# A change to a kernel

A Trainium2 kernel in raw Bass. Each change is traced through the code before it is run; then its result is given, and at the end why.

## The inputs

From the reference program:

~~~python
D_MODEL = 2048
BATCH = 1
SEQ = 256
DEPTH = 1
DEC_BATCH = 1
DEC_SEQ = 256
PAST_LEN = 128
RET_HEADS = 8
RET_DK = 128
RET_DV = 128
RET_QK = RET_HEADS * RET_DK
RET_WIDTH = RET_HEADS * RET_DV
CHUNK = 128
DIFF_HEADS = 8
DIFF_DQK = 64
DIFF_DV = 128
DIFF_QK = DIFF_HEADS * 2 * DIFF_DQK
DIFF_WIDTH = DIFF_HEADS * DIFF_DV
Q_BLOCK = 128
MIX_WIDTH = RET_WIDTH + DIFF_WIDTH
P_IN = 2 * RET_QK + 2 * RET_WIDTH + 2 * DIFF_QK + DIFF_WIDTH
PEER_HEADS = 8
PEER_NKEYS = 128
PEER_N = PEER_NKEYS * PEER_NKEYS
PEER_QDIM = 256
PEER_TOPK = 16
TOKEN_BLOCK = 128
EPS = 1e-6
kernel_name = "hybrid_retention_diffattn_peer_encoder"
_drawn_inputs = setup_inputs
def setup_inputs(seed: int = 0) -> dict:
    key = jax.random.key(seed)
    ks = jax.random.split(key, 32)
    f32 = jnp.float32
    nrm = lambda k, shape, s: jax.random.normal(k, shape, f32) * s
    base_logit = jnp.log(2.0 ** (5.0 + jnp.arange(RET_HEADS, dtype=f32)) - 1.0)
    return {
        "x_prompt": nrm(ks[0], (BATCH, SEQ, D_MODEL), 1.0),
        "x_sample": nrm(ks[1], (DEC_BATCH, DEC_SEQ, D_MODEL), 1.0),
        "c_prompt": nrm(ks[2], (BATCH, D_MODEL), 1.0),
        "c_sample": nrm(ks[3], (DEC_BATCH, D_MODEL), 1.0),
        "ada_w": nrm(ks[4], (DEPTH, D_MODEL, 6 * D_MODEL), 0.5 * D_MODEL ** -0.5),
        "ada_b": nrm(ks[5], (DEPTH, 6 * D_MODEL), 0.02),
        "mix_pre_w": 1.0 + nrm(ks[6], (DEPTH, D_MODEL), 0.02),
        "mix_post_w": 1.0 + nrm(ks[7], (DEPTH, D_MODEL), 0.02),
        "ffn_pre_w": 1.0 + nrm(ks[8], (DEPTH, D_MODEL), 0.02),
        "ffn_post_w": 1.0 + nrm(ks[9], (DEPTH, D_MODEL), 0.02),
        "w_in": nrm(ks[10], (DEPTH, D_MODEL, P_IN), D_MODEL ** -0.5),
        "w_out": nrm(ks[11], (DEPTH, MIX_WIDTH, D_MODEL), MIX_WIDTH ** -0.5),
        "ret_decay_fwd": base_logit[None] + nrm(ks[12], (DEPTH, RET_HEADS), 0.1),
        "ret_decay_bwd": base_logit[None] + nrm(ks[13], (DEPTH, RET_HEADS), 0.1),
        "ret_gn_w": 1.0 + nrm(ks[14], (DEPTH, RET_WIDTH), 0.02),
        "diff_lambda_q1": nrm(ks[15], (DEPTH, DIFF_DQK), 0.1),
        "diff_lambda_k1": nrm(ks[16], (DEPTH, DIFF_DQK), 0.1),
        "diff_lambda_q2": nrm(ks[17], (DEPTH, DIFF_DQK), 0.1),
        "diff_lambda_k2": nrm(ks[18], (DEPTH, DIFF_DQK), 0.1),
        "diff_subln_w": 1.0 + nrm(ks[19], (DEPTH, DIFF_DV), 0.02),
        "peer_w_query": nrm(ks[20], (DEPTH, D_MODEL, PEER_HEADS * PEER_QDIM), D_MODEL ** -0.5),
        "peer_sub_keys": nrm(ks[21], (DEPTH, PEER_HEADS, 2, PEER_NKEYS, PEER_QDIM // 2), (PEER_QDIM // 2) ** -0.5),
        "peer_u": nrm(ks[22], (DEPTH, PEER_N, D_MODEL), D_MODEL ** -0.5),
        "peer_v": nrm(ks[23], (DEPTH, PEER_N, D_MODEL), D_MODEL ** -0.5),
    }
def setup_inputs(seed=0):
    import zlib
    import numpy as np
    out = dict(_drawn_inputs(seed))
    spreads = {}
    factors = {'ffn_post_w': 8.0, 'ret_gn_w': 2.908}
    for name, (base, spread) in spreads.items():
        noise = np.random.default_rng([zlib.crc32(name.encode()), seed]).standard_normal(out[name].shape)
        drawn = base * np.exp(spread * noise) if base else spread * noise
        out[name] = __import__('jax').numpy.asarray(drawn.astype(out[name].dtype))
    for name, factor in factors.items():
        out[name] = (out[name] * factor).astype(out[name].dtype)
    return out
~~~

## The kernel

This version passes the check below. Parts that the changes do not touch are left out, as marked.

~~~python
import math
import numpy as np
P = 128
D = 2048
KD = D // P
SEQ = 256
GROUPS = 2
TPG = SEQ // P
NT = GROUPS * TPG
T = NT * P
HEADS = 8
DQK = 64
MODS = 6
NB = 512
ADA_BLOCKS = 2 * D // NB
LATE = 3 * KD
HEAD_COLS = LATE // 8
# ... lines 18 to 23 stand in the diff
LAM_INIT = 0.8 - 0.6 * math.exp(-0.3 * 0)
PEER_HEADS = 8
NKEYS = 128
TOPK = 16
SLOTS = PEER_HEADS * TOPK
WOC = 256
# ... lines 30 to 34 left out
ND = T - P - XT
# ... lines 36 to 40 left out
RAW = 3
# ... lines 42 to 74 left out
def build_program(nc, x, ct, c_rows, ada_w, ada_wt, ada_b, rows, w_t, w_v, w_o, w_q, keys_t, decay, lams, post1, pre2, post2,
# ... lines 76 to 80 left out
    ALU, ACT, AX = mybir.AluOpType, mybir.ActivationFunctionType, mybir.AxisListType.X
    ds = bass.ds
    with ExitStack() as ctx:
# ... lines 84 to 88 left out
        sizes = [NT * D, NT * D, NT * D, 14336]
        arena = sbuf("arena", [P, sum(sizes)])
        X0, H0, M0, W0 = (sum(sizes[:n]) for n in range(4))
        big_x, big_h, big_m, big_w = (arena[:, a:a + n] for a, n in zip((X0, H0, M0, W0), sizes))
        small = sbuf("small", [P, 11264])
        def placed(name, at, shape, dtype=f32):
            return nc.alloc_sbuf_tensor_at("sb_" + name, shape, dtype, offset=base + 4 * at)
        def rounded(name, at, shape):
            return placed(name, at, shape, f32r)
        ret_out = sbuf("ret_out", [P, 8 * P])
        tops = sbuf("tops", [P, PIECE])
# ... lines 100 to 105 stand in the diff
        w_raw = placed("w_raw", W0, [P, 2, WT])
        w_high = rounded("w_high", W0 + 2 * WT, [P, 2, WT])
        w_low = rounded("w_low", W0 + 4 * WT, [P, 2, WT])
        mix_out_sb = big_w[:, 6 * WT:6 * WT + 2 * T].rearrange("p (w t) -> p w t", w=2)
        o_sb = big_h[:, :].rearrange("p (t d) -> p t d", t=NT)
        mix_t = big_m[:, :].rearrange("p (k t) -> p k t", k=KD)
        def carver(arena):
            at = [0]
            def take(n):
                at[0] += n
                assert at[0] <= arena.shape[1], at[0]
                return arena[:, at[0] - n:at[0]]
            return take
        take = carver(small)
# ... lines 120 to 122 left out
        gate = take(NT * P).rearrange("p (t c) -> p t c", t=NT)
# ... lines 124 to 137 left out
        silu_r, silu_re = (small[0:GROUPS * KD, a:a + P] for a in (4096, 4096 + P))
        silu_b = big_x[:, 0:GROUPS * D].rearrange("p (g d) -> p g d", g=GROUPS)
        col_ring = big_x[:, GROUPS * D:GROUPS * D + 4 * PIECE].rearrange("p (r d) -> p r d", r=4)
# ... lines 141 to 148 stand in the diff
        raw_ring = placed("raw_ring", X0 + LOOP, [P, RAW, D])
        raw_lo = rounded("raw_lo", X0 + LOOP, [P, RAW, D])
        h2a = o_sb[:, 0, :]
# ... lines 152 to 165 left out
        take = carver(placed("route_a", at, [P, D // 2]))
# ... lines 167 to 172 left out
        take = carver(placed("kept", at, [P, 512]))
        eidx_a = take(SLOTS).bitcast(u32)
        gates_a = take(SLOTS)
        eidx_x = take(XSLOTS).bitcast(u32)
# ... lines 177 to 183 stand in the diff
        w_hi = rounded("w_hi", at, [P, S8 + 2, ND])
        w_lo = rounded("w_lo", at + (S8 + 2) * ND, [P, S8 + 2, ND])
        early_w = placed("early_w", at + (S8 + 2) * ND, [P, S8 + 2, ND])
        stage = [placed(f"stage{n}", a, [P, NKEYS, STAGE]) for n, a in enumerate((at, M0))]
        take = carver(placed("route_b", at, [P, 7 * D // 2]))
# ... lines 189 to 214 left out
        take = carver(tiny)
        ss_x = take(8)
        rstd_x = take(8)
        nt_a, nt_b, nt_y = take(8), take(8), take(8)
# ... lines 219 to 225 left out
        bn6 = take(NT * 6).rearrange("p (t s) -> p t s", t=NT)
        mv = take(NT * 2).rearrange("p (t s) -> p t s", t=NT)
# ... lines 228 to 233 stand in the diff
        dif_ss = take(4)
        sub_w = take(1)
        late_all = take(SLOTS)
        mod_cols = late_all[:, 0:GROUPS * LATE].rearrange("p (g c) -> p g c", g=GROUPS)
# ... lines 238 to 240 left out
        take = carver(ret_out)
# ... lines 242 to 248 stand in the diff
        def bank(i):
            return psum[:, i * NB:(i + 1) * NB]
        names = """consts rows_in x_in cols_in sumsq silu_e silu colsT cols_ev a1_cols lg_e lam_e lg_rdy
            silu_rows silu_out silu_in col_in0 col_in1 col_in2 col_in3 col_a col_used late_cols late_t late_row late_out bias_in silu_w gate2_cols gate2_t gate2_bias gate2_row gate2_out
# ... lines 253 to 259 stand in the diff
            gr_in0 gr_in1 gr_in2 gr_used hid_gelu hid_w fin_in last_in pick_x yt_done sq_done zs y y_out
            dve pool spare""".split()
        S = {n: semaphore("s_" + n) for n in names}
        block = ctx.enter_context(nc.Block())
        def wait(eng, name, value):
            if not isinstance(value, int) or value > 0:
                eng.wait_ge(S[name], value)
        def wait_alone(eng, name, value):
            wait(eng, name, value)
            eng.sem_inc(S["spare"], 1)
        PRE1, GN, SUB = 4 * KD, 5 * KD, 5 * KD + HEADS
# ... lines 271 to 274 left out
        def _(sp):
            sp.dma_start(silu_c, ct).then_inc(S["consts"], 16)
            sp.dma_start(silu_r, c_rows).then_inc(S["consts"], 16)
            sp.dma_start(ident[:, :], ident_c).then_inc(S["consts"], 16)
            sp.dma_start(iota[:, :], iota_c).then_inc(S["consts"], 16)
            sp.dma_start(lg_all, decay.partition_broadcast(P)).then_inc(S["rows_in"], 16)
            sp.dma_start(lam_in, lams.partition_broadcast(P)).then_inc(S["rows_in"], 16)
            sp.dma_start(cols_in[MOD_ROWS:MOD_ROWS + KD + HEADS + 1, :], rows).then_inc(S["cols_in"], 16)
            def ada_load(n, r):
                sp.dma_start(ada_ring[r], ada_w[ds(n, 1)].rearrange("a p k n -> p (a k) n")).then_inc(S[f"ada_in{r}"], 16)
                sp.dma_start(bias_rows[:, r, :], ada_b[:, ds(n * NB, NB)].partition_broadcast(GROUPS)).then_inc(S[f"ada_in{r}"], 16)
# ... lines 286 to 313 left out
            def col_load(h, n):
                if not (isinstance(h, int) and h == 0 and n < 4):
                    wait(sp, "col_used", h * PIECES + n - 3)
                sp.dma_start(col_ring[:, n % 4, :], ada_wt[ds(h * HEAD_COLS + n // 2, 1), :, n % 2, :].rearrange("a p k -> p (a k)"))\
                    .then_inc(S[f"col_in{n % 4}"], 16)
            def mix_store(a):
                sp.wait_ge(S["out_te"], 2 * a + 2)
                for w in range(2):
                    sp.dma_start(mix_d[w, ds(a, 1)].rearrange("a p t -> p (a t)"), mix_out_sb[:, w, :]).then_inc(S["mix_out"], 16)
            def head_loads(h, first=False, second=False, last=False):
                for n in range(8):
                    if n == 0 and not first:
                        wait(sp, "dif_sd", 4 * (h - 1))
                        sp.dma_start(alibi, alibi_c[ds(h - 1, 1)].rearrange("a p t k -> p (a t) k")).then_inc(S["alibi_in"], 16)
# ... lines 328 to 337 left out
                piece_load(0, n)
# ... lines 339 to 344 stand in the diff
            sp.wait_ge(S["silu_in"], 32)
            head_loads(0, first=True)
            head_loads(1, second=True)
            with sp.Fori(2, HEADS - 1) as h:
                head_loads(h)
# ... lines 350 to 411 stand in the diff
            def unit_load(k):
# ... lines 413 to 433 stand in the diff
            for n in range(6, 2 * PEER_HEADS):
                sp.wait_ge(S["q_mm"], n - 3)
                query_load(n)
# ... lines 437 to 502 left out
        def _(pe):
# ... lines 504 to 529 left out
            def split_products(b, parts, start, stop):
                (a_hi, a_lo), (b_hi, b_lo) = parts
                mm(b, a_hi, b_hi, start=start, stop=False)
                mm(b, a_hi, b_lo, start=False, stop=False)
                return mm(b, a_lo, b_hi, start=False, stop=stop)
# ... lines 535 to 558 left out
                    pe.sem_inc(S["proj"], 1)
            def ret_scores(a, g):
                wait(pe, "proj_ev", 8 * a + 2)
                wait(pe, "out_te", 2 * (a - 1) + g + 1)
                for s in range(TPG):
                    last = mm(bank(4 + g)[:, s * SEQ:(s + 1) * SEQ], k_t[:, (g * TPG + s) * P:(g * TPG + s + 1) * P],
                              q_t[:, g * SEQ:(g + 1) * SEQ], start=True, stop=True)
                last.then_inc(S["ret_s"], 1)
# ... lines 567 to 596 left out
            def dif_values(a, u):
# ... lines 598 to 607 left out
            def out_transposes(a, w):
# ... lines 609 to 617 left out
            def head_step(h, a):
# ... lines 619 to 643 left out
            head_step(0, None)
# ... lines 645 to 683 stand in the diff
                if n < 2:
# ... lines 685 to 692 left out
            def key_scores(hd):
                for m in range(2):
                    wait(pe, "q_ev", 2 * hd + m + 1)
                    wait(pe, "sc_dve", 2 * (hd - 2) + m + 1)
                    for t in range(NT):
# ... lines 698 to 704 stand in the diff
                if hd:
# ... lines 706 to 712 left out
            def up_product(k, b, i, place, r):
# ... lines 714 to 717 left out
                if i < 2 * KD:
                    kk, part = i // 2, h2_lo if i % 2 else h2_hi
# ... lines 720 to 725 left out
                kk = i - 2 * KD
# ... lines 727 to 807 left out
        def _(act):
# ... lines 809 to 831 left out
            def decay_exp(a):
                act.wait_ge(S["dlog"], a + 1)
                wait(act, "ret_pd", 2 * a)
                acti(decay_tab, decay_log, ACT.Exp).then_inc(S["dtab"], 1)
# ... lines 836 to 853 left out
            def soft_exp(a, u):
                wait(act, "dif_m", 4 * a + u // TPG * TPG + 2)
                for m in range(2):
                    last = acti(soft[:, u, m, :], soft[:, u, m, :], ACT.Exp, bias=nmax[:, u, m:m + 1],
                                accum_out=esum[:, u, m:m + 1])
                last.then_inc(S["dif_e"], 1)
            def attn_evacuate(a, u):
                wait(act, "dif_t", 4 * a + u + 1)
                wait(act, "dif_v", 4 * (a - 1) + u + 1)
                acti(attn_t[:, u, :, :], bank(4 + u % 2)[:, 0:SEQ].rearrange("p (s q) -> p s q", s=TPG), ACT.Copy)\
                    .then_inc(S["dif_te"], 1)
            def dif_square(a, u):
                wait(act, "dif_v", 4 * a + u + 1)
                acti(soft[:, u, 0, 0:P], bank(6 + u % 2)[:, 0:P], ACT.Square, accum_out=dif_ss[:, u:u + 1])\
                    .then_inc(S["dif_sq"], 1)
            def out_evacuate(a, w):
# ... lines 870 to 872 left out
                scale = sub_w if w else cols[:, ds(GN + a, 1)]
                acti(mix_out_sb[:, w, :], bank(4 + w), ACT.Copy, scale=scale).then_inc(S["out_te"], 1)
            def head_step(h, a, last=False):
# ... lines 876 to 914 left out
            head_step(0, None)
            head_step(1, 0)
# ... lines 917 to 968 stand in the diff
                acti(qt_sb[:, m, :], bank(m), ACT.Copy).then_inc(S["q_ev"], 1)
            def unit_high(k):
                wait(act, f"un_in{k % RAW}", 16 * (k // RAW + 1))
                wait(act, "un_half", k - 1)
                wait(act, "un_lo", k - 1)
                acti(raw_hi[:, k % 2, :], raw_ring[:, k % RAW, :], ACT.Copy).then_inc(S["un_hi"], 1)
            def up_gelu(k, b):
# ... lines 976 to 978 left out
                acti(kept(b) if b < EARLY else gelu_sb[:, b % 2, :], bank(b % 2)[:, 0:ND], ACT.Gelu).then_inc(S["gelu"], 1)
            def w_high_part(b):
                wait(act, "gated", b + 1)
                acti(w_hi[:, slot_of(b), :], kept(b) if b < EARLY else gelu_sb[:, b % 2, :], ACT.Copy).then_inc(S["w_hi"], 1)
# ... lines 983 to 1044 left out
        def _(dve):
            vec = nc.vector
            chain = [0]
            def link(ins):
                chain[0] += 1
                ins.then_inc(S["dve"], 1)
                dve.wait_ge(S["dve"], chain[0])
# ... lines 1052 to 1060 left out
            def rsqrt(link, out_, v, y, a):
                link(vec.tensor_scalar(a.bitcast(i32), v.bitcast(i32), 1, None, ALU.logical_shift_right))
                link(vec.tensor_scalar(y.bitcast(i32), a.bitcast(i32), -1.0, float(RSQRT_MAGIC), ALU.mult, ALU.add))
                for n in range(3):
                    link(vec.scalar_tensor_tensor(a, y, -0.5, y, ALU.mult, ALU.mult))
                    link(vec.scalar_tensor_tensor(a, a, 1.0, v, ALU.mult, ALU.mult))
                    link(vec.scalar_tensor_tensor(out_ if n == 2 else y, a, 1.5, y, ALU.add, ALU.mult))
# ... lines 1068 to 1141 left out
            def ret_decay(a, g, link):
                wait(dve, "ret_s", 2 * a + g + 1)
                wait(dve, "dtab", a + 1)
                wait(dve, "ret_v", 2 * (a - 1) + g + 1)
                for s in range(TPG):
                    last = vec.tensor_tensor(ret_p[:, g, s, :], bank(4 + g)[:, s * SEQ:(s + 1) * SEQ],
                                             decay_tab[:, P * (1 - s):P * (1 - s) + SEQ], ALU.mult)
                last.then_inc(S["ret_pd"], 1)
# ... lines 1150 to 1159 left out
            def dif_combine(a, u, link):
                wait(dve, "dif_e", 4 * a + u + 1)
                wait(dve, "dif_t", 4 * (a - 1) + u + 1)
                link(vec.reciprocal(coef[:, u, :], esum[:, u, :]))
                vec.tensor_scalar(coef[:, u, 1:2], coef[:, u, 1:2], lam[:, 0:1], None, ALU.mult)
                link(vec.tensor_scalar(attn[:, u, :], soft[:, u, 0, :], coef[:, u, 0:1], None, ALU.mult))
                vec.scalar_tensor_tensor(attn[:, u, :], soft[:, u, 1, :], coef[:, u, 1:2], attn[:, u, :], ALU.mult, ALU.add)\
                    .then_inc(S["dif_c"], 1)
# ... lines 1168 to 1196 left out
                vec.tensor_tensor(gate[:, t, :], e_g[:, t, :], bank(t)[:, P:2 * P], ALU.mult).then_inc(S["gate"], 1)
            def late_piece(n, w, silu, place, part, used):
# ... lines 1199 to 1204 left out
                vec.tensor_tensor_reduce(out=w, in0=w, in1=silu[1], scale=1.0, scalar=0.0, op0=ALU.mult, op1=ALU.add,
                                         accum_out=mod_part[:, half, 1, c:c + 1]).then_inc(S["col_used"], 1)
            def late_pieces(h, pieces):
                for n in pieces:
                    half, place = n % 2, n % 4
# ... lines 1210 to 1215 left out
            def head_step(h, a, link):
# ... lines 1217 to 1246 left out
            def plain(ins, alone=False):
# ... lines 1248 to 1252 left out
            with dve.Fori(2, HEADS) as h:
                c = Chain(chain[0] - 2 * PER_HEAD, h, PER_HEAD)
                head_step(h, h - 1, c)
# ... lines 1256 to 1311 stand in the diff
                link(last)
# ... lines 1313 to 1468 left out
            for t in range(NT):
# ... lines 1470 to 1474 left out
                wait(dve, "y", t - RAW + 1)
                vec.tensor_tensor(z, y, gate2_sb[t // TPG], ALU.mult).then_inc(S["zs"], 1)
# ... lines 1477 to 1479 left out
                vec.scalar_tensor_tensor(last_x[t], z, nt_y[:, 4 + t:5 + t], last_x[t], ALU.mult, ALU.add).then_inc(S["y"], 1)
        @block.gpsimd
        def _(pool):
            with pool.Fori(0, HEADS) as h:
                for n in range(8):
                    wait(pool, "w_high", 8 * h + n + 1)
# ... lines 1486 to 1496 stand in the diff
                ins.then_inc(S["pool"], 1)
                pool.wait_ge(S["pool"], steps[0])
# ... lines 1499 to 1573 left out
    mod_d = nc.dram_tensor("mod_scratch", (GROUPS, MODS * D), mybir.dt.float32).ap()
    silu_d = nc.dram_tensor("silu_scratch", (GROUPS, D), mybir.dt.float32).ap()
    mix_d = nc.dram_tensor("mix_scratch", (2, HEADS, P, T), mybir.dt.float32).ap()
    g_d = nc.dram_tensor("table_scratch", (NSTAGE, P, NKEYS * STAGE), mybir.dt.float32).ap()
    x1_d = nc.dram_tensor("x1_scratch", (T, D), mybir.dt.float32).ap()
# ... lines 1579 to 1581 left out
~~~

## The check

Each version is built for the chip and then run in the instruction-level simulator with its race detector on. The run must end, and the outputs must be finite and agree with the reference within bounds. A version can fail by a data race, a semaphore race, a deadlock, NaN or inf, wrong values, a read of memory that it has not written, or a refusal by the build. The simulator fills memory that was never written with NaN and refuses most reads of bytes that still belong to an earlier tile.

## Change 1, to the kernel above

~~~diff
--- before.py
+++ after.py
@@ -18,6 +18,7 @@
 PIECE = D // 2
 PIECES = 2 * HEAD_COLS
 LAST_PIECES = 2 * KD
+PER_BLOCK = 5
 WT = KD * P
 WV = KD // 4 * 3 * P
 EPS = 1e-6
@@ -100,6 +101,7 @@
         ident = sbuf("ident", [P, P])
         cols = sbuf("cols", [P, 96])
         tiny = sbuf("tiny", [P, 512])
+        SM = sum(sizes)
         x_sb = big_x[:, :].rearrange("p (t d) -> p t d", t=NT)
         h_hi = rounded("h_hi", H0, [P, KD, T])
         h_lo = rounded("h_lo", M0, [P, KD, T])
@@ -141,8 +143,17 @@
         ada_ring = [a.rearrange("p (k n) -> p k n", k=KD) for a in ada_ring]
         mix_hi = rounded("mix_hi", X0, [P, KD, T])
         mix_lo = rounded("mix_lo", M0, [P, KD, T])
-        post1_sb, pre2_sb = (small[:, i * D:(i + 1) * D] for i in (1, 2))
-        coefs = [[big_w[:, i * D:(i + 1) * D] for i in (4, 5, 6)], [small[:, 3 * D:4 * D], small[:, 4 * D:5 * D], big_w[:, 0:D]]]
+        post1_sb = small[:, 2 * D:3 * D]
+        gate1_sb = [small[:, (4 - g) * D:(5 - g) * D] for g in range(GROUPS)]
+        x_t = [placed(f"x_t{t}", SM + a, [P, D])[:, :] for t, a in enumerate((0, D, 2 * D, 5 * D))]
+        pre2_row, scale2_row0, shift2_row0, scale2_row1 = (big_x[:, n * D:(n + 1) * D] for n in (1, 2, 3, 0))
+        shift2_row1 = big_w[:, 0:D]
+        scale2_rows, shift2_rows = (scale2_row0, scale2_row1), (shift2_row0, shift2_row1)
+        take = carver(big_w[:, 6 * WT + 2 * T:6 * WT + 4 * T])
+        mod_bias, mod_late = take(P)[0:GROUPS * LATE, :], take(P)[0:GROUPS * LATE, :]
+        rows2 = take(P)[0:3 * KD, :]
+        diag = take(2 * P).rearrange("p (r c) -> p r c", r=2)
+        junk_o = mix_out_sb.rearrange("p w t -> p (w t)").rearrange("p (r c) -> p r c", c=WOC)
         h2_t = placed("h2_t", M0, [P, KD, T])
         LOOP = D
         h2x = placed("h2x", X0, [P, D])[:, :]
@@ -177,7 +188,6 @@
         gates_x = take(XSLOTS)
         hid_all = take(DOTS)
         pick_x = take(XT)
-        SM = sum(sizes)
         at = SM + D
         raw_hi = rounded("raw_hi", at, [P, 2, D])
         at += 2 * D
@@ -228,6 +238,8 @@
         nmax = take(4 * 2).rearrange("p (u m) -> p u m", u=4)
         esum = take(4 * 2).rearrange("p (u m) -> p u m", u=4)
         coef = take(4 * 2).rearrange("p (u m) -> p u m", u=4)
+        shift2_cols, scale2_cols = (cols[:, n * 2 * KD:(n + 1) * 2 * KD].rearrange("p (g k) -> p g k", g=GROUPS) for n in range(2))
+        ss_part = cols[:, 4 * KD:4 * KD + 4 * 8].rearrange("p (t b) -> p t b", t=NT)
         iota = sbuf("iota", [P, NKEYS])
         iota16 = iota[:, 0:TOPK]
         ss_out = take(4)
@@ -242,7 +254,6 @@
         ret_o = take(NT * P).rearrange("p (t c) -> p t c", t=NT)
         diff_o = take(NT * P).rearrange("p (t c) -> p t c", t=NT)
         products = tops[:, :]
-        mod_bias, mod_late = tops[0:GROUPS * LATE, 0:P], tops[0:GROUPS * LATE, P:2 * P]
         silu_w = [placed(f"silu_w{g}", a, [P, D])[:, :] for g, a in enumerate((SM, SM + 5 * D))]
         col_ring_w = placed("col_ring_w", SM + D, [P, 2, PIECE])
         psum = ctx.enter_context(nc.psum_tensor("ps_all", [P, 8 * NB], f32))
@@ -253,7 +264,7 @@
             ada_in0 ada_in1 ada_mm ada_row mod_out0 mod_out1 xs xtr h_tmp h_high h_low
             w_in0 w_in1 w_high w_low mix_out mix_in alibi_in proj proj_v proj_ev gate
             dlog dtab ret_s ret_pd ret_v ret_n dif_s dif_sd dif_m dif_e dif_c dif_t dif_te dif_v dif_sq dif_n out_t out_te
-            mix_hi mix_lo wo_half wo_mm wo_act wo_dve coef_in gate1_in shift2_in coef o_sq x1 x1_sq h2 h2tr h2tr_ev
+            mix_hi mix_lo mix_lo_p mod2 wo_half wo_mm wo_ev coef_in coef o_sq x2_in x1 x1_sq diag row_in h2 h2tr h2tr_ev h2tr_dv
             wq_a wq_b wq_in0 wq_in1 wq_in2 wq_in3 key_in q_mm q_ev sc_mm sc_dve route dec gl_in gl_exp
             h2_hi h2_lo g_fin bs_t bs_ev g_hot g_mm g_ev g_out0 g_out1 g_quarter0 g_quarter1 g_quarter2 g_quarter3
             x1_out h2x_in xe_in un_in0 un_in1 un_in2 un_hi un_lo un_half un_done g_in0 g_in1 gelu gated w_hi w_lo y_ev
@@ -339,6 +350,11 @@
             sp.wait_ge(S["cols_ev"], 1)
             sp.wait_ge(S["lg_rdy"], 1)
             sp.dma_start(dist, dist_c).then_inc(S["rows_in"], 16)
+            for g in range(GROUPS):
+                sp.dma_start(mod_bias[g * LATE:(g + 1) * LATE, :], ada_b[0, 2 * D:5 * D].rearrange("(c p) -> c p", p=P))\
+                    .then_inc(S["bias_in"], 16)
+            sp.dma_start(rows2[0:2 * KD, :], ada_b[0, 3 * D:5 * D].rearrange("(c p) -> c p", p=P)).then_inc(S["bias_in"], 16)
+            sp.dma_start(rows2[2 * KD:3 * KD, :], pre2[0].rearrange("(c p) -> c p", p=P)).then_inc(S["bias_in"], 16)
             sp.wait_ge(S["xtr"], KD)
             for g in range(GROUPS):
                 sp.dma_start(silu_b[:, g, :], silu_d[g:g + 1, :].partition_broadcast(P)).then_inc(S["silu_in"], 16)
@@ -350,62 +366,56 @@
             head_loads(HEADS - 1, last=True)
             sp.wait_ge(S["dif_sd"], 4 * (HEADS - 1))
             sp.dma_start(alibi, alibi_c[HEADS - 1]).then_inc(S["alibi_in"], 16)
-            mix_store(HEADS - 2)
             def wo_load(b, half):
                 wait(sp, "w_low", 8 * HEADS + 2 * b + half - 1)
                 sp.dma_start(w_raw[:, half, :], w_o[ds(b, 1), half].rearrange("a p k n -> p (a k n)")).then_inc(S[f"w_in{half}"], 16)
             for half in range(2):
                 wo_load(0, half)
+            mix_store(HEADS - 2)
             sp.wait_ge(S["proj"], 8 * HEADS)
-            def coef_load(g, n):
-                v = (2, 4, 3)[n]
-                return sp.dma_start(coefs[g][n], mod_d[g:g + 1, v * D:(v + 1) * D].partition_broadcast(P))
-            def mix_load(heads):
-                sp.wait_ge(S["mix_out"], 32 * heads.stop)
-                for w in range(2):
-                    sp.dma_start(mix_t[:, w * HEADS + heads.start:w * HEADS + heads.stop, :], mix_d[w, heads].rearrange("a p t -> p a t"))\
-                        .then_inc(S["mix_in"], 16)
-            mix_load(slice(0, HEADS - 1))
-            sp.wait_ge(S["col_used"], HEADS * PIECES)
-            for g in range(GROUPS):
-                sp.dma_start(mod_bias[g * LATE:(g + 1) * LATE, :], ada_b[0, 2 * D:5 * D].rearrange("(c p) -> c p", p=P))\
-                    .then_inc(S["bias_in"], 16)
-            mix_store(HEADS - 1)
-            mix_load(slice(HEADS - 1, HEADS))
+            sp.wait_ge(S["mix_out"], 32 * (HEADS - 1))
+            for w in range(2):
+                sp.dma_start(mix_t[:, w * HEADS:(w + 1) * HEADS - 1, :], mix_d[w, 0:HEADS - 1].rearrange("a p t -> p a t"))\
+                    .then_inc(S["mix_in"], 16)
             sp.wait_ge(S["late_row"], 1)
             for g in range(GROUPS):
                 sp.dma_start(mod_d[g, 2 * D:5 * D].rearrange("(c p) -> c p", p=P), mod_late[g * LATE:(g + 1) * LATE, :])\
                     .then_inc(S["late_out"], 16)
-            sp.wait_ge(S["late_out"], 32)
+            sp.wait_ge(S["late_out"], 16 * GROUPS)
+            def mod_row(dst, g, v, name):
+                sp.dma_start(dst, mod_d[g:g + 1, v * D:(v + 1) * D].partition_broadcast(P)).then_inc(S[name], 16)
             sp.wait_ge(S["out_te"], 2 * HEADS)
+            sp.dma_start(post1_sb, post1.partition_broadcast(P)).then_inc(S["coef_in"], 16)
+            for g in range(GROUPS):
+                mod_row(gate1_sb[g], g, 2, "coef_in")
             for g in range(GROUPS):
                 sp.dma_start(silu_w[g], silu_d[g:g + 1, :].partition_broadcast(P)).then_inc(S["silu_w"], 16)
             def last_col_load(n):
                 wait(sp, "col_used", HEADS * PIECES + n - 1)
                 sp.dma_start(col_ring_w[:, n % 2, :], ada_wt[LATE + n // 2, :, n % 2, :]).then_inc(S[f"col_in{n % 2}"], 16)
-            for n in range(2):
-                last_col_load(n)
-            sp.dma_start(pre2_sb, pre2.partition_broadcast(P)).then_inc(S["coef_in"], 16)
-            for g, n in ((1, 0), (1, 1), (0, 2)):
-                coef_load(g, n).then_inc(S["coef_in"], 16)
+            begun = 0
             for n in range(2, 2 * (D // WOC)):
                 wo_load(n // 2, n % 2)
-                for c in range(2 * n - 2, 2 * n if n < 2 * (D // WOC) - 1 else LAST_PIECES):
+                upto = min(PER_BLOCK * (n - 1) // 2 + 1, LAST_PIECES)
+                for c in range(begun, upto):
                     last_col_load(c)
+                begun = upto
             sp.wait_ge(S["col_used"], HEADS * PIECES + LAST_PIECES)
-            sp.dma_start(post1_sb, post1.partition_broadcast(P)).then_inc(S["coef_in"], 16)
+            sp.wait_ge(S["coef"], GROUPS)
+            for t in range(NT):
+                sp.dma_start(x_t[t], x[t * P:(t + 1) * P, :]).then_inc(S["x2_in"], 16)
             sp.wait_ge(S["wo_mm"], D // WOC * NT)
-            for n in range(2):
-                coef_load(0, n).then_inc(S["gate1_in"], 16)
-            for t in range(NT):
-                sp.dma_start(x_sb[:, t, :], x[t * P:(t + 1) * P, :]).then_inc(S["x_in"], 16)
-            coef_load(1, 2).then_inc(S["shift2_in"], 16)
             sp.dma_start(wq_first[0][:, :, :], w_q[0, 0]).then_inc(S["wq_a"], 16)
+            sp.wait_ge(S["x1_sq"], 1)
             sp.dma_start(keys_sb, keys_t).then_inc(S["key_in"], 16)
             sp.dma_start(wq_first[1][:, :, :], w_q[0, 1]).then_inc(S["wq_b"], 16)
             for t in range(NT):
                 sp.wait_ge(S["x1"], t + 1)
-                sp.dma_start(x1_d[t * P:(t + 1) * P, :], x_sb[:, t, :]).then_inc(S["x1_out"], 16)
+                sp.dma_start(x1_d[t * P:(t + 1) * P, :], o_sb[:, t, :]).then_inc(S["x1_out"], 16)
+            sp.dma_start(pre2_row, pre2.partition_broadcast(P)).then_inc(S["row_in"], 16)
+            for g in range(GROUPS):
+                mod_row(scale2_rows[g], g, 4, "row_in")
+                mod_row(shift2_rows[g], g, 3, "row_in")
             def query_load(n):
                 w = n - 2
                 sp.dma_start(wq_ring[w % 4][:, :, :], w_q[n // 2, n % 2]).then_inc(S[f"wq_in{w % 4}"], 16)
@@ -413,21 +423,18 @@
                 kind, n = ORDER[k]
                 rows_ = u_t[n] if kind == "up" else v_t[n // VG, n % VG]
                 sp.dma_start(raw_ring[:, k % RAW, :], rows_).then_inc(S[f"un_in{k % RAW}"], 16)
-            sp.wait_ge(S["h2tr"], 8)
+            sp.wait_ge(S["x1_out"], 16 * NT)
+            sp.wait_ge(S["h2tr"], 12)
             query_load(2)
-            sp.wait_ge(S["h2"], NT)
-            sp.wait_ge(S["x1_sq"], NT)
-            sp.wait_ge(S["x1_out"], 16 * NT)
+            query_load(3)
+            sp.wait_ge(S["h2"], 2)
             for a in range(XG):
                 sp.dma_start(h2x[a * XT:(a + 1) * XT, :], o_sb[P - XT:P, NT - 1, :]).then_inc(S["h2x_in"], 16)
             query_load(4)
-            sp.wait_ge(S["h2tr"], 12)
-            query_load(3)
-            sp.wait_ge(S["h2tr"], 16)
+            for k in range(RAW):
+                unit_load(k)
             sp.wait_ge(S["h2x_in"], 16 * XG)
             query_load(5)
-            for k in range(RAW):
-                unit_load(k)
             for g in range(GROUPS):
                 sp.dma_start(gate2_bias[g * KD:(g + 1) * KD, :], ada_b[0, 5 * D:MODS * D].rearrange("(c p) -> c p", p=P))\
                     .then_inc(S["gate2_bias"], 16)
@@ -645,39 +652,76 @@
             head_step(1, 0)
             with pe.Fori(2, HEADS) as h:
                 head_step(h, h - 1)
-            head_step(None, HEADS - 1)
+            def wo_part(t, r, half, kks):
+                for kk in kks:
+                    k, c, toks = half * KD // 2 + kk, slice(kk * WOC, (kk + 1) * WOC), slice(t * P, (t + 1) * P)
+                    last = split_products(bank(4 * r + t)[:, 0:WOC], ((mix_hi[:, k, toks], mix_lo[:, k, toks]),
+                                                                      (w_high[:, half, c], w_low[:, half, c])), k == 0, k == KD - 1)
+                return last
             def wo_block(b, r):
                 for half in range(2):
                     wait(pe, "w_low", 8 * HEADS + 2 * b + half + 1)
                     for t in range(NT):
-                        for kk in range(KD // 2):
-                            k, c, toks = half * KD // 2 + kk, slice(kk * WOC, (kk + 1) * WOC), slice(t * P, (t + 1) * P)
-                            last = split_products(bank(4 * r + t)[:, 0:WOC], ((mix_hi[:, k, toks], mix_lo[:, k, toks]),
-                                                                              (w_high[:, half, c], w_low[:, half, c])),
-                                                  k == 0, k == KD - 1)
+                        last = wo_part(t, r, half, range(KD // 2))
                         if half:
                             last.then_inc(S["wo_mm"], 1)
                     if not half:
                         last.then_inc(S["wo_half"], 1)
-            pe.wait_ge(S["out_te"], 2 * HEADS)
+            a, early = HEADS - 1, range(KD // 2 - 1)
+            for g in range(GROUPS):
+                ret_scores(a, g)
+            for u in range(2):
+                dif_scores(a, u)
+            pe.wait_ge(S["gate"], NT * HEADS)
             pe.wait_ge(S["late_cols"], 1)
-            nc.tensor.transpose(bank(7)[0:GROUPS * LATE, 0:P], late_all[:, 0:GROUPS * LATE], ident[:, :]).then_inc(S["late_t"], 1)
-            pe.wait_ge(S["mix_lo"], 4)
-            wo_block(0, 0)
-            pe.wait_ge(S["late_row"], 1)
+            pe.wait_ge(S["bias_in"], 64)
+            nc.tensor.transpose(bank(0)[0:GROUPS * LATE, 0:P], late_all[:, 0:GROUPS * LATE], ident[:, :]).then_inc(S["late_t"], 1)
+            nc.tensor.transpose(bank(1)[:, 0:3 * KD], rows2, ident[0:3 * KD, 0:3 * KD]).then_inc(S["late_t"], 1)
+            for u in range(2, 4):
+                dif_scores(a, u)
+            for g in range(GROUPS):
+                ret_values(a, g)
+            for u in range(2):
+                dif_transposes(a, u)
+            for u in range(2):
+                dif_values(a, u)
+            for u in range(2, 4):
+                dif_transposes(a, u)
+            for u in range(2, 4):
+                dif_values(a, u)
+            out_transposes(a, 0)
+            pe.wait_ge(S["mod2"], 1)
+            pe.wait_ge(S["w_low"], 8 * HEADS + 1)
+            pe.wait_ge(S["mix_lo"], 1)
+            for t in range(NT):
+                wo_part(t, 0, 0, early)
+            out_transposes(a, 1)
+            pe.wait_ge(S["w_low"], 8 * HEADS + 2)
+            pe.wait_ge(S["mix_lo_p"], 1)
+            for t in range(NT):
+                wo_part(t, 0, 1, early)
+            pe.wait_ge(S["mix_lo"], 3)
+            for t in range(NT):
+                last = wo_part(t, 0, 0, (KD // 2 - 1,))
+            last.then_inc(S["wo_half"], 1)
+            for t in range(NT):
+                wo_part(t, 0, 1, (KD // 2 - 1,)).then_inc(S["wo_mm"], 1)
             wo_block(1, 1)
             with pe.Fori(1, D // WOC // 2) as i:
                 for r in range(2):
-                    wait(pe, "wo_dve" if r else "wo_act", NT * i)
+                    wait(pe, "wo_ev", NT * (2 * i + r - 1))
                     wo_block(2 * i + r, r)
-            pe.wait_ge(S["wo_act"], NT * D // WOC // 2)
             for t in range(NT):
-                pe.wait_ge(S["h2"], t + 1)
+                pe.wait_ge(S["diag"], t + 1)
+                if t < 2:
+                    pe.wait_ge(S["wo_ev"], D // WOC * NT)
+                else:
+                    pe.wait_ge(S["h2tr_ev"], 4 * (t - 1))
                 for kk in range(4):
-                    wait(pe, "h2tr_ev", 4 * (t - 1) + kk + 1)
                     for j in range(4):
                         k = 4 * kk + j
-                        last = nc.tensor.transpose(bank(kk)[:, j * P:(j + 1) * P], o_sb[:, t, k * P:(k + 1) * P], ident[:, :])
+                        last = mm(bank(4 * (t % 2) + kk)[:, j * P:(j + 1) * P], o_sb[:, t, k * P:(k + 1) * P], diag[:, t % 2, :],
+                                  start=True, stop=True)
                     last.then_inc(S["h2tr"], 1)
             def query(hd, m):
                 n = 2 * hd + m
@@ -698,7 +742,8 @@
                         last = mm(bank(2 + m + 4 * (hd % 2))[:, t * P:(t + 1) * P], qt_sb[:, m, t * P:(t + 1) * P],
                                   keys_sb[:, (2 * hd + m) * NKEYS:(2 * hd + m + 1) * NKEYS], start=True, stop=True)
                     last.then_inc(S["sc_mm"], 1)
-            pe.wait_ge(S["h2tr_ev"], 4 * NT)
+            pe.wait_ge(S["h2tr_ev"], 12)
+            pe.wait_ge(S["h2tr_dv"], 4)
             pe.wait_ge(S["key_in"], 16)
             for hd in range(PEER_HEADS):
                 query(hd, 0)
@@ -917,52 +962,69 @@
             with act.Fori(2, HEADS - 1) as h:
                 head_step(h, h - 1)
             head_step(HEADS - 1, HEADS - 2, last=True)
-            head_step(None, HEADS - 1)
-            for n, heads in enumerate((slice(0, HEADS - 1), slice(HEADS - 1, HEADS))):
-                act.wait_ge(S["mix_in"], 32 * (n + 1))
-                act.wait_ge(S["late_t"], 1)
-                for w in range(2):
-                    ks = slice(w * HEADS + heads.start, w * HEADS + heads.stop)
-                    acti(mix_hi[:, ks, :], mix_t[:, ks, :], ACT.Copy).then_inc(S["mix_hi"], 1)
             def wo_high(b, half):
                 wait(act, f"w_in{half}", 16 * (4 * HEADS + b + 1))
-                if not (isinstance(b, int) and b == 0):
+                if b:
                     wait(act, "wo_mm" if half else "wo_half", NT * b if half else b)
                 acti(w_high[:, half, :], w_raw[:, half, :], ACT.Copy).then_inc(S["w_high"], 1)
-            def wo_turn(i, last=False):
-                wo_high(2 * i + 1, 0)
+            def mix_high(w):
+                act.wait_ge(S["mix_in"], 32)
+                act.wait_ge(S["col_used"], HEADS * PIECES)
+                ks = slice(w * HEADS, (w + 1) * HEADS - 1)
+                acti(mix_hi[:, ks, :], mix_t[:, ks, :], ACT.Copy).then_inc(S["mix_hi"], 1)
+            a = HEADS - 1
+            decay_exp(a)
+            act.wait_ge(S["proj"], 8 * HEADS)
+            wo_high(0, 0)
+            for u in range(2):
+                soft_exp(a, u)
+            wo_high(0, 1)
+            for u in range(2, 4):
+                soft_exp(a, u)
+            for u in range(2):
+                attn_evacuate(a, u)
+            mix_high(0)
+            for u in range(2):
+                dif_square(a, u)
+            for u in range(2, 4):
+                attn_evacuate(a, u)
+            mix_high(1)
+            for u in range(2, 4):
+                dif_square(a, u)
+            for w in range(2):
+                k = w * HEADS + a
+                act.wait_ge(S["out_t"], 2 * a + w + 1)
+                acti(mix_t[:, k, :], bank(4 + w), ACT.Copy, scale=sub_w if w else cols[:, GN + a:GN + a + 1]).then_inc(S["out_te"], 1)
+                act.wait_ge(S["out_te"], 2 * a + w + 1)
+                acti(mix_hi[:, k, :], mix_t[:, k, :], ACT.Copy).then_inc(S["mix_hi"], 1)
+            for b in range(D // WOC):
+                if b + 1 < D // WOC:
+                    wo_high(b + 1, 0)
                 for t in range(NT):
-                    wait_alone(act, "wo_mm", (2 * i) * NT + t + 1)
-                    acti(o_sb[:, t, ds(2 * i * WOC, WOC)], bank(t)[:, 0:WOC], ACT.Copy).then_inc(S["wo_act"], 1)
-                wo_high(2 * i + 1, 1)
-                if not last:
-                    for half in range(2):
-                        wo_high(2 * i + 2, half)
-            act.wait_ge(S["proj"], 8 * HEADS)
-            for half in range(2):
-                wo_high(0, half)
-            with act.Fori(0, D // WOC // 2 - 1) as i:
-                wo_turn(i)
-            wo_turn(D // WOC // 2 - 1, last=True)
-            act.wait_ge(S["wo_dve"], NT * D // WOC // 2)
-            act.wait_ge(S["wo_act"], NT * D // WOC // 2)
-            junk = psum[:, 4 * NB:8 * NB]
-            for t in range(NT):
-                wait(act, "o_sq", t)
-                acti(junk, o_sb[:, t, :], ACT.Square, accum_out=ss_x[:, t:t + 1]).then_inc(S["o_sq"], 1)
-            def h2_evacuate(t):
-                for kk in range(4):
+                    act.wait_ge(S["wo_mm"], b * NT + t + 1)
+                    wait(act, "o_sq", b * NT + t - 3)
+                    acti(junk_o[:, t, :], bank(4 * (b % 2) + t)[:, 0:WOC], ACT.Square, accum_out=ss_part[:, t, b:b + 1]).then_inc(S["o_sq"], 1)
+                if b + 1 < D // WOC:
+                    wo_high(b + 1, 1)
+            def x1_square(t):
+                act.wait_ge(S["x1"], t + 1)
+                acti(x_t[t], o_sb[:, t, :], ACT.Square, accum_out=ss_x[:, 4 + t:5 + t]).then_inc(S["x1_sq"], 1)
+            def h2_evacuate(t, kks):
+                for kk in kks:
                     act.wait_ge(S["h2tr"], 4 * t + kk + 1)
-                    acti(h2_t[:, 4 * kk:4 * kk + 4, t * P:(t + 1) * P], bank(kk).rearrange("p (j c) -> p j c", j=4), ACT.Copy)\
-                        .then_inc(S["h2tr_ev"], 1)
-            act.wait_ge(S["o_sq"], NT)
-            for t in range(NT):
-                act.wait_ge(S["x1"], t + 1)
-                wait(act, "x1_sq", t)
-                acti(junk, x_sb[:, t, :], ACT.Square, accum_out=ss_x[:, 4 + t:5 + t]).then_inc(S["x1_sq"], 1)
-                if t >= 1:
-                    h2_evacuate(t - 1)
-            h2_evacuate(NT - 1)
+                    for j in range(4):
+                        k = 4 * kk + j
+                        last = acti(h2_t[:, k, t * P:(t + 1) * P], bank(4 * (t % 2) + kk)[:, j * P:(j + 1) * P], ACT.Identity,
+                                    scale=scale2_cols[:, t // TPG, k:k + 1], bias=shift2_cols[:, t // TPG, k:k + 1])
+                    last.then_inc(S["h2tr_ev"], 1)
+            for t in range(3):
+                x1_square(t)
+            h2_evacuate(0, range(2))
+            x1_square(3)
+            h2_evacuate(0, range(2, 4))
+            h2_evacuate(1, range(4))
+            for t in range(2, NT):
+                h2_evacuate(t, range(2))
             def query_evacuate(hd, m):
                 wait(act, "q_mm", 2 * hd + m + 1)
                 wait(act, "sc_mm", 2 * (hd - 1) + m + 1)
@@ -1256,56 +1318,101 @@
                 c.done()
             chain[0] += (HEADS - 2) * PER_HEAD
             dve.sem_inc(S["late_cols"], 1)
-            head_step(None, HEADS - 1, plain)
-            dve.wait_ge(S["late_t"], 1)
-            dve.wait_ge(S["bias_in"], 32)
-            vec.tensor_tensor(mod_late, bank(7)[0:GROUPS * LATE, 0:P], mod_bias, ALU.add).then_inc(S["late_row"], 1)
-            for n, heads in enumerate((slice(0, HEADS - 1), slice(HEADS - 1, HEADS))):
-                for w in range(2):
-                    ks = slice(w * HEADS + heads.start, w * HEADS + heads.stop)
-                    dve.wait_ge(S["mix_hi"], 2 * n + w + 1)
-                    vec.tensor_tensor(mix_lo[:, ks, :], mix_t[:, ks, :], mix_hi[:, ks, :].bitcast(f32), ALU.subtract)\
-                        .then_inc(S["mix_lo"], 1)
-            def coef_products(g):
-                vec.tensor_tensor(coefs[g][0], coefs[g][0], post1_sb, ALU.mult).then_inc(S["coef"], 1)
-                vec.scalar_tensor_tensor(coefs[g][1], coefs[g][1], 1.0, pre2_sb, ALU.add, ALU.mult).then_inc(S["coef"], 1)
+            a = HEADS - 1
+            for g in range(GROUPS):
+                ret_decay(a, g, plain)
+            for u in range(2):
+                dif_soft(a, u, plain)
+            dve.wait_ge(S["late_t"], 2)
+            dve.wait_ge(S["bias_in"], 64)
+            vec.tensor_tensor(mod_late, bank(0)[0:GROUPS * LATE, 0:P], mod_bias, ALU.add).then_inc(S["late_row"], 1)
+            shift2_b, scale2_b, pre2_b = (bank(1)[:, n * KD:(n + 1) * KD].unsqueeze(1).to_broadcast([P, GROUPS, KD]) for n in range(3))
+            vec.tensor_tensor(shift2_cols, mod_cols[:, :, KD:2 * KD], shift2_b, ALU.add)
+            link(vec.tensor_tensor(scale2_cols, mod_cols[:, :, 2 * KD:3 * KD], scale2_b, ALU.add))
+            vec.scalar_tensor_tensor(scale2_cols, scale2_cols, 1.0, pre2_b, ALU.add, ALU.mult).then_inc(S["mod2"], 1)
+            for u in range(2, 4):
+                dif_soft(a, u, plain)
+            for u in range(2):
+                dif_combine(a, u, plain)
+            ret_norm(a, plain)
+            for u in range(2, 4):
+                dif_combine(a, u, plain)
+            def mix_low(ks, n):
+                dve.wait_ge(S["mix_hi"], n)
+                vec.tensor_tensor(mix_lo[:, ks, :], mix_t[:, ks, :], mix_hi[:, ks, :].bitcast(f32), ALU.subtract)\
+                    .then_inc(S["mix_lo"], 1)
+            mix_low(slice(0, HEADS - 1), 1)
+            for pair in range(2):
+                dif_norm(a, pair, plain)
+            for w in range(2):
+                mix_low(slice(w * HEADS + a, w * HEADS + a + 1), 3 + w)
+            dve.wait_ge(S["late_row"], 1)
+            dve.wait_ge(S["coef_in"], 16 * (1 + GROUPS))
+            for g in range(GROUPS):
+                vec.tensor_tensor(gate1_sb[g], gate1_sb[g], post1_sb, ALU.mult).then_inc(S["coef"], 1)
             dve.wait_ge(S["silu_w"], 16 * GROUPS)
-            dve.wait_ge(S["late_out"], 16 * GROUPS)
-            for i in range(D // WOC // 2):
-                for n in range(i * LAST_PIECES // 4, (i + 1) * LAST_PIECES // 4):
+            dve.wait_ge(S["coef"], GROUPS)
+            def wo_evacuate(b, t):
+                wait(dve, "o_sq", b * NT + t + 1)
+                vec.tensor_tensor(o_sb[:, t, b * WOC:(b + 1) * WOC], bank(4 * (b % 2) + t)[:, 0:WOC],
+                                  gate1_sb[t // TPG][:, b * WOC:(b + 1) * WOC], ALU.mult).then_inc(S["wo_ev"], 1)
+            LAST = D // WOC - 1
+            for b in range(LAST + 1):
+                for n in range(b * PER_BLOCK, min((b + 1) * PER_BLOCK, LAST_PIECES)):
                     half = n % 2
                     late_piece(n, col_ring_w[:, half, :], [silu_w[g][:, half * PIECE:(half + 1) * PIECE] for g in range(GROUPS)],
                                half, 16 * (HEADS * PIECES // 4 + n // 2 + 1), HEADS * PIECES + n)
-                for t in range(NT):
-                    wait(dve, "wo_mm", (2 * i + 1) * NT + t + 1)
-                    vec.tensor_copy(o_sb[:, t, (2 * i + 1) * WOC:(2 * i + 2) * WOC], bank(4 + t)[:, 0:WOC]).then_inc(S["wo_dve"], 1)
+                if b < LAST:
+                    for t in range(NT):
+                        wo_evacuate(b, t)
+            def root(tiles, out_):
+                link(vec.tensor_scalar(nt_a[:, 0:2], ss_x[:, tiles], 1.0 / D, EPS, ALU.mult, ALU.add))
+                rsqrt(link, out_, nt_a[:, 0:2], nt_y[:, 0:2], nt_b[:, 0:2])
+            def o_root(first):
+                tiles = slice(first, first + 2)
+                dve.wait_ge(S["o_sq"], LAST * NT + first + 2)
+                link(vec.tensor_reduce(ss_x[:, tiles], ss_part[:, tiles, :], axis=AX, op=ALU.add))
+                root(tiles, rstd_x[:, tiles])
+            def residual(t):
+                dve.wait_ge(S["wo_ev"], LAST * NT + t + 1)
+                dve.wait_ge(S["x2_in"], 16 * NT)
+                vec.scalar_tensor_tensor(o_sb[:, t, :], o_sb[:, t, :], rstd_x[:, t:t + 1], x_t[t], ALU.mult, ALU.add).then_inc(S["x1"], 1)
+            def x1_root(first):
+                dve.wait_ge(S["x1_sq"], first + 2)
+                root(slice(4 + first, 6 + first), rstd_x[:, 4 + first:6 + first])
+                for t in range(first, first + 2):
+                    wait(dve, "h2tr", 4 * (t - 1))
+                    vec.tensor_scalar(diag[:, t % 2, :], ident[:, :], rstd_x[:, 4 + t:5 + t], None, ALU.mult).then_inc(S["diag"], 1)
+            wo_evacuate(LAST, 0)
+            wo_evacuate(LAST, 1)
+            o_root(0)
+            residual(0)
+            residual(1)
+            wo_evacuate(LAST, 2)
+            wo_evacuate(LAST, 3)
+            o_root(2)
+            residual(2)
+            x1_root(0)
+            residual(3)
+            x1_root(2)
+            for t in range(2, NT):
+                for kk in range(2, 4):
+                    dve.wait_ge(S["h2tr"], 4 * t + kk + 1)
+                    for j in range(4):
+                        k = 4 * kk + j
+                        last = vec.tensor_scalar(h2_t[:, k, t * P:(t + 1) * P], bank(4 * (t % 2) + kk)[:, j * P:(j + 1) * P],
+                                                 scale2_cols[:, t // TPG, k:k + 1], shift2_cols[:, t // TPG, k:k + 1], ALU.mult, ALU.add)
+                    last.then_inc(S["h2tr_dv"], 1)
             dve.wait_ge(S["col_used"], HEADS * PIECES + LAST_PIECES)
             vec.tensor_tensor(gate2_cols, mod_part[:, 0], mod_part[:, 1], ALU.add).then_inc(S["gate2_cols"], 1)
-            dve.wait_ge(S["coef_in"], 16 * 5)
-            coef_products(1)
-            dve.wait_ge(S["gate1_in"], 32)
-            coef_products(0)
-            dve.wait_ge(S["o_sq"], NT)
-            link(vec.tensor_scalar(nt_a[:, 0:NT], ss_x[:, 0:NT], 1.0 / D, EPS, ALU.mult, ALU.add))
-            rsqrt(link, rstd_x[:, 0:NT], nt_a[:, 0:NT], nt_y[:, 0:NT], nt_b[:, 0:NT])
-            for g in range(GROUPS):
-                gate1_sb, scale2_sb, shift2_sb = coefs[g]
-                dve.wait_ge(S["coef"], 2 * GROUPS)
-                if g:
-                    dve.wait_ge(S["shift2_in"], 16)
-                for tt in range(TPG):
-                    t = g * TPG + tt
-                    link(vec.scalar_tensor_tensor(o_sb[:, t, :], o_sb[:, t, :], rstd_x[:, t:t + 1], gate1_sb, ALU.mult, ALU.mult))
-                    dve.wait_ge(S["x_in"], 16 * 2 * NT)
-                    vec.tensor_tensor(x_sb[:, t, :], x_sb[:, t, :], o_sb[:, t, :], ALU.add).then_inc(S["x1"], 1)
-                tiles = slice(4 + g * TPG, 4 + (g + 1) * TPG)
-                dve.wait_ge(S["x1_sq"], (g + 1) * TPG)
-                link(vec.tensor_scalar(nt_a[:, 0:TPG], ss_x[:, tiles], 1.0 / D, EPS, ALU.mult, ALU.add))
-                rsqrt(link, rstd_x[:, tiles], nt_a[:, 0:TPG], nt_y[:, 0:TPG], nt_b[:, 0:TPG])
-                for tt in range(TPG):
-                    t = g * TPG + tt
-                    link(vec.scalar_tensor_tensor(o_sb[:, t, :], x_sb[:, t, :], rstd_x[:, 4 + t:5 + t], scale2_sb, ALU.mult, ALU.mult))
-                    vec.tensor_tensor(o_sb[:, t, :], o_sb[:, t, :], shift2_sb, ALU.add).then_inc(S["h2"], 1)
+            dve.wait_ge(S["row_in"], 16 * (1 + 2 * GROUPS))
+            dve.wait_ge(S["x1_out"], 16 * NT)
+            dve.wait_ge(S["h2tr"], 4 * NT)
+            dve.wait_ge(S["x1"], NT)
+            for g, t in enumerate((0, NT - 1)):
+                link(vec.scalar_tensor_tensor(scale2_rows[g], scale2_rows[g], 1.0, pre2_row, ALU.add, ALU.mult))
+                link(vec.scalar_tensor_tensor(o_sb[:, t, :], o_sb[:, t, :], rstd_x[:, 4 + t:5 + t], scale2_rows[g], ALU.mult, ALU.mult))
+                vec.tensor_tensor(o_sb[:, t, :], o_sb[:, t, :], shift2_rows[g], ALU.add).then_inc(S["h2"], 1)
             def top16(values, work, best, where, link):
                 for t in range(NT):
                     last = vec.max(best[:, t, 0:8], values(t))
@@ -1486,11 +1593,16 @@
                     w = WT if n < 4 else WV
                     nc.gpsimd.tensor_tensor(w_low[:, n % 2, 0:w], w_raw[:, n % 2, 0:w], w_high[:, n % 2, 0:w].bitcast(f32), ALU.subtract)\
                         .then_inc(S["w_low"], 1)
-            with pool.Fori(0, D // WOC) as b:
+            for b in range(D // WOC):
                 for half in range(2):
                     wait(pool, "w_high", 8 * HEADS + 2 * b + half + 1)
                     nc.gpsimd.tensor_tensor(w_low[:, half, :], w_raw[:, half, :], w_high[:, half, :].bitcast(f32), ALU.subtract)\
                         .then_inc(S["w_low"], 1)
+                if b == 0:
+                    pool.wait_ge(S["mix_hi"], 2)
+                    ks = slice(HEADS, 2 * HEADS - 1)
+                    nc.gpsimd.tensor_tensor(mix_lo[:, ks, :], mix_t[:, ks, :], mix_hi[:, ks, :].bitcast(f32), ALU.subtract)\
+                        .then_inc(S["mix_lo_p"], 1)
             steps = [0]
             def link(ins):
                 steps[0] += 1
~~~

### Trace

1. Inventory.
- Constants and layout: `PER_BLOCK`; `SM` moved up. New views: `post1_sb`, `gate1_sb`, `x_t` in small and ret_out; rows in big_x and `big_w[:, 0:D]`; `mod_bias`, `mod_late`, `rows2`, `diag` in the big_w tail; `junk_o` over `mix_out_sb`; `shift2_cols`, `scale2_cols`, `ss_part` over `cols`.
- Semaphores: `mix_lo_p mod2 wo_ev x2_in diag row_in h2tr_dv` added; `wo_act wo_dve gate1_in shift2_in` dropped.
- SP: early bias loads, wo loads before the store, new coefficient, x, row, query and unit order.
- PE: last head unrolled, first wo block split, scaled transposes through `diag`.
- ACT: last head unrolled, block squares, x1 squares, part of h2_t.
- DVE: last head unrolled, mod columns, gated evacuation, two-tile roots, two h2 rows.
- Pool: static wo loop plus one mix_lo slice.

2. Space. X0=0, H0=8192, M0=16384, W0=24576, SM=38912. WT=2048, so w_raw, w_high and w_low end at big_w 12288; `mix_out_sb` is 12288..13312. The new carver has 1024 and takes 128+128+128+256=640. `cols` splits 0..32, 32..64, 64..96 exactly. `x_t[3]` is SM+10240..12288: 1024 from small's end (11264) and the 1024 of `ret_out`, which is `silu_w[1]`'s span. All fit.

3. Who else is in the `cols` bytes? The last `GN` read is column 87, for `out_te`. `ss_part[:, t, b]` hits 87 at t=2, b=7, on ACT, behind ACT's own wait for `out_te` that follows that read. Columns 0..63 are overwritten by DVE in the last head; their old readers are in omitted lines.

4. Mod columns. `bias_in` receives four DMAs, 64, and both readers wait 64. rows2 rows 0..15 are shift bias, 16..31 scale bias, 32..47 pre2; the transpose gives bank(1)[:, 0:48]. `mod_cols` starts at vector 2, so KD:2KD is shift and 2KD:3KD scale. Each DVE instruction has one PSUM tensor. The scale product follows a `link`. PE overwrites banks 0 and 1 only after `mod2`. Whether every v evacuation from banks 0 and 1 precedes `gate` 32 lies in omitted lines.

5. First wo block counts. `mix_hi` goes 1, 2 (heads 0..6, both w), then 3, 4. DVE raises `mix_lo` to 1, 2, 3; Pool raises `mix_lo_p` after `mix_hi` 2. PE reads k 0..6 after `mix_lo` 1, k 8..14 after `mix_lo_p` 1, k 7 and 15 after `mix_lo` 3. Is 3 too small for k=15? No: w=0's big slice is 1 and the head-7 slices are 2 and 3. start is only at k=0, stop only at k=15, one group per bank 0..3, so the Trainium skill's PSUM rule that a first_mm clears its bank's bits harms no other open group; out_transposes use other banks.

6. Last-head cycle hunt. ACT stops at `wo_high(0, 0)` for w_in0 528; SP's `wo_load(0, 0)` needs w_low 63, from head 7's own pieces. DVE stops at `late_t` 2; PE gets there after dif_scores 0 and 1, needing gate 32, late_cols, bias. ACT's `mix_high(0)` needs mix_in 32: mix_out 224, which `mix_store(6)` supplies after out_te 14. DVE's `mix_low(..., 1)` precedes dif_norm, and ACT raises that count before its first dif_square. Pool waits mix_hi 2 after w_low 66. No cycle. `decay_exp(7)` needs dlog 8, whose producer is in omitted lines.

7. Memory of that stage. mix_t and mix_lo share M0; SP writes after proj 64, ACT writes k=7 and 15 after proj 64 as well, and DVE's slices are disjoint. mix_hi over col_ring waits col_used 96. `junk_o` over mix_out_sb: the store's completion leads to mix_in, which ACT has waited for.

8. wo loop. For block n PE waits wo_ev 4(n-1): n=2 needs 4, n=7 needs 24, so the bank's previous user is evacuated. Evacuation waits o_sq 4b+t+1, so ACT and DVE never read the bank together. ACT's junk rewrite waits 4b+t-3, exactly its previous square. w_high half 0 waits wo_half b, half 1 wo_mm 4b; the split block raises wo_half once after k=7 of t=3 and wo_mm four times.

9. Could the column ring block SP? upto for n=2,3,4,5,6,7 is 3,6,8,11,13,16; n=13 gives 31, n=14 gives 32. At n=2, c=2 waits col_used 97, piece 0. At n=3, c=5 waits 100, pieces 0..3 of block 0. At n=4, c=7 waits 102: piece 5 needs block 0 evacuated, whose weights are in. At n=8, c=17 needs piece 15, thus block 2 evacuated: weights 4,5 and ACT's wo_high(3,0) weight 6 are loaded. At n=13, c=30 needs piece 28, block 4 evacuated, weights to 10. It moves.

10. small overlays. post1 and gate1 arrive after out_te 16; coef_in 48 is all three DMAs. x_t[2] covers post1: SP waited coef 2. x_t[0], [1], [3] cover silu_w and col_ring_w: col_used 128. x_t avoids gate1 at 3D..5D.

11. Tail order. Block 7: evacuate 0, 1 (wo_ev 30), o_sq 30, residual 0, 1; then 2, 3 up to 32, residual 2. x1_root(0) waits x1_sq 2. ACT runs squares 0..2, then h2_evacuate(0), whose PE work needs only diag 1; then square 3 after residual 3. x1_root(2) waits x1_sq 4; diag slot 0 for t=2 waits h2tr 4, slot 1 for t=3 waits 8. PE t=2 waits h2tr_ev 4, t=3 waits 8. Totals: ACT 4+4+2+2=12, DVE 4; query waits both. ACT takes kk 0,1 and DVE 2,3, separate banks.

12. Values. Squares are of raw o; the residual is o·gate1·post1·rstd+x. `mm(o, diag)` gives o transposed times the token's rstd; then scale2 and shift2 per column. Same formula as before. The scalars reach their readers behind `link` waits, as same-engine reads require.

13. h2 rows. row_in 80 is five DMAs. DVE overwrites tiles 0 and 3 after h2tr 16, x1_out 64, x1 4; h2tr 16 implies x1_sq 4. Units land on big_x D..4D and h2x on 0..D only after h2 2. Query loads 2 and 3 wait x1_out 64 and h2tr 12. The wq_ring, wq_first and keys_sb places are in omitted lines; keys waiting x1_sq 1 would cover x_t[0].

14. Weighing. No printed line yields a fault. The riskiest new access is the first PE write over banks 0 and 1 within the last head; `pe.wait_ge(S["gate"], NT * HEADS)` and then `mod2` close it as printed. Remaining doubt is in omitted placements, the dlog producer and any hidden wait on h2. The forecast is that it passes.

Verdict before the run: it passes the check (chance of passing: 77 in 100).

### Result

The version passed the check. It also gave the right result on a Trainium2 chip.

## Why change 1 passed

A near version failed with a semaphore race:

~~~text
SemaphoreRace: DVE (I-15005) waits for semaphore $183 s_x2_in >= 16, which can be met by SP (I-635) (incremented it to 16) and also by SP (I-638) (incremented it to 64): on hardware the wait may pass after either.
~~~

From that version to this one:

~~~diff
--- before.py
+++ after.py
@@ -1376,5 +1376,5 @@
             def residual(t):
                 dve.wait_ge(S["wo_ev"], LAST * NT + t + 1)
-                dve.wait_ge(S["x2_in"], 16)
+                dve.wait_ge(S["x2_in"], 16 * NT)
                 vec.scalar_tensor_tensor(o_sb[:, t, :], o_sb[:, t, :], rstd_x[:, t:t + 1], x_t[t], ALU.mult, ALU.add).then_inc(S["x1"], 1)
             def x1_root(first):
~~~

SP issues four loads of `x_t[t]`, one per tile, and all of them raise `x2_in` by 16 with no wait between them. The Trainium skill's DMA page says that one transfer runs on up to 16 SDMA engines that finish independently, and that early engine completions of a later transfer can fill the count meant for an earlier one. That page's rule decides the case: an intermediate value does not say which bytes have landed. The only safe value is the full 64.

`dve.wait_ge(S["x2_in"], 16 * NT)` in `residual` asks for exactly that before `x_t[t]` is read.

The near version had `dve.wait_ge(S["x2_in"], 16)` on that line. Its message says that the wait for 16 can be met by I-635 or by I-638, which took the count to 64. Those are likely the loads of `x_t[0]` and `x_t[3]`. With 16, `residual(0)` could add an `x_t[0]` that has not fully landed; wrong data from this was not run.

The loads themselves overwrite `silu_w`, `col_ring_w` and `post1_sb`. SP's waits on `col_used` at 128 and `coef` at 2 protect those bytes, as the code shows.

The trace in hindsight. The forecast was right, but no step tested the wait that the near version broke. Step 10 closed only the overwriting of old bytes by the `x_t` loads, and step 11 ran `residual` without naming `x2_in`. Four loads times 16 gives 64, which is `16 * NT`.

Step 11 is false in "whose PE work needs only diag 1": PE also waits `wo_ev` 32 for tiles 0 and 1. DVE issues the four last evacuations before `diag` 1, so the order still closes. The step also puts all of `h2_evacuate(0)` before square 3: ACT runs only `h2_evacuate(0, range(2))` before `x1_square(3)`, and the other two banks after it.

Steps 3, 4, 6 and 13 left old readers of `cols`, the v evacuations, the `dlog` producer and the query and key placements to omitted lines. The pass shows no fault there in the simulator, and the chip run gave the right result.

To carry over. When a change adds several DMAs that raise one semaphore with no wait between them, check that every wait on it for them asks for the full sum, here `16 * NT`, and not for the reader's own share.
